# A change to a kernel

A Trainium2 kernel in Tile. Each change is traced through the code before it is run; then its result is given, and at the end why.

## The inputs

From the reference program:

~~~python
D_MODEL = 1024
BATCH = 1
SEQ = 512
DEPTH = 2
DEC_BATCH = 1
DEC_SEQ = 256
PAST_LEN = 128
N_MIXERS = 2
N_ATTN_LAYERS = (DEPTH + 1) // 2
N_CONV_LAYERS = DEPTH // 2
HEAD_DIM = 64
N_HEADS = D_MODEL // HEAD_DIM
N_KV_HEADS = N_HEADS // 4
Q_PER_KV = N_HEADS // N_KV_HEADS
WINDOW = 128
BLOCK = 128
N_BUCKETS = 32
MAX_DISTANCE = 128
CONV_WIDTH = 3
D_FF = 4 * D_MODEL
PLE_DIM = 256
EPS = 1e-6
NEG_INF = -1e30
kernel_name = "hybrid_swa_shortconv_encoder"
_drawn_inputs = setup_inputs
def setup_inputs(seed: int = 0) -> dict:
    key = jax.random.key(seed)
    ks = jax.random.split(key, 20)
    f32 = jnp.float32
    D = D_MODEL
    qkv_w = (N_HEADS + 2 * N_KV_HEADS) * HEAD_DIM
    def nrm(k, shape, scale):
        return jax.random.normal(k, shape, f32) * scale
    return {
        "x_prompt": nrm(ks[0], (BATCH, SEQ, D), 1.0),
        "x_sample": nrm(ks[1], (DEC_BATCH, DEC_SEQ, D), 1.0),
        "p_prompt": nrm(ks[2], (DEPTH, BATCH, SEQ, PLE_DIM), 1.0),
        "p_sample": nrm(ks[3], (DEPTH, DEC_BATCH, DEC_SEQ, PLE_DIM), 1.0),
        "rel_bias": nrm(ks[4], (N_BUCKETS, N_HEADS), 0.3),
        "attn_w_qkv": nrm(ks[5], (N_ATTN_LAYERS, D, qkv_w), D ** -0.5),
        "attn_w_o": nrm(ks[6], (N_ATTN_LAYERS, N_HEADS * HEAD_DIM, D), (N_HEADS * HEAD_DIM) ** -0.5),
        "attn_sink": nrm(ks[7], (N_ATTN_LAYERS, N_HEADS), 0.5),
        "conv_w_in": nrm(ks[8], (N_CONV_LAYERS, D, 3 * D), D ** -0.5),
        "conv_w": nrm(ks[9], (N_CONV_LAYERS, CONV_WIDTH, D), CONV_WIDTH ** -0.5),
        "conv_w_out": nrm(ks[10], (N_CONV_LAYERS, D, D), D ** -0.5),
        "mlp_w_up": nrm(ks[11], (DEPTH, D, D_FF), D ** -0.5),
        "mlp_w_down": nrm(ks[12], (DEPTH, D_FF, D), D_FF ** -0.5),
        "ple_w_gate": nrm(ks[13], (DEPTH, D, D), D ** -0.5),
        "ple_w_proj": nrm(ks[14], (DEPTH, PLE_DIM, D), PLE_DIM ** -0.5),
        "norm_mix": 1.0 + nrm(ks[15], (DEPTH, D), 0.05),
        "norm_mlp": 1.0 + nrm(ks[16], (DEPTH, D), 0.05),
        "norm_ple": 1.0 + nrm(ks[17], (DEPTH, D), 0.05),
        "final_norm": 1.0 + nrm(ks[18], (D,), 0.05),
    }
def setup_inputs(seed=0):
    import zlib
    import numpy as np
    out = dict(_drawn_inputs(seed))
    spreads = {}
    factors = {'attn_sink': 54.835, 'norm_ple': 6.243}
    for name, (base, spread) in spreads.items():
        noise = np.random.default_rng([zlib.crc32(name.encode()), seed]).standard_normal(out[name].shape)
        drawn = base * np.exp(spread * noise) if base else spread * noise
        out[name] = __import__('jax').numpy.asarray(drawn.astype(out[name].dtype))
    for name, factor in factors.items():
        out[name] = (out[name] * factor).astype(out[name].dtype)
    return out
~~~

## The kernel

This version passes the check below. Parts that the changes do not touch are left out, as marked.

~~~python
import itertools
from contextlib import ExitStack
import numpy as np
import concourse.bass as bass
import concourse.tile as tile
from concourse import mybir
from concourse._compat import with_exitstack
from concourse.masks import make_identity
F32 = mybir.dt.float32
F32R = mybir.dt.float32r
AF = mybir.ActivationFunctionType
ALU = mybir.AluOpType
PSUM = bass.MemoryType.PSUM
DRAM = bass.MemoryType.DRAM
P = 128
D = 1024
KB = D // P
SEQS = (512, 256)
T = sum(SEQS)
HEADS, KV, HD = 16, 4, 64
# ... lines 21 to 24 left out
CH = 1024
BM, BS, BO, BT, BL = 1, 3, 1, 2, 5
NA = 1
FG = 4
NG = FF // (FG * P)
H = T // 2
# ... lines 31 to 35 left out
def trunk_kernel(ctx: ExitStack, tc: tile.TileContext, a: dict, out: bass.AP):
# ... lines 37 to 40 left out
    slots = ctx.enter_context(tc.tile_pool(name="slots", bufs=1))
    wp = ctx.enter_context(tc.tile_pool(name="wp", bufs=2))
# ... lines 43 to 49 left out
    def tap(t, m):
        return vec[:, (7 + t) * KB + m : (7 + t) * KB + m + 1]
# ... lines 52 to 60 left out
    def split(hi, lo, src):
        first = act.activation(hi, src, AF.Copy)
        dve.tensor_tensor(lo, src, hi.bitcast(F32), ALU.subtract)
        return first.ins
    def fetch(src):
        raw = wp.tile([P, CH], F32, name="wraw", bufs=3)
        nc.sync.dma_start(raw[:, : src.shape[1]], src)
        return raw
    def weight(src, n, raw=None, tag="w"):
        m = CH if src is None else src.shape[1]
        if raw is None:
            raw = fetch(src)
        pool, bufs = (wp, 2) if tag == "w" else (more, 1)
        hi, lo = (pool.tile([P, CH], F32R, tag=f"{tag}{p}", name=f"{tag}{p}", bufs=bufs) for p in ("hi", "lo"))
        split(hi[:, :m], lo[:, :m], raw[:, :m])
        return blocks(hi[:, :m], n), blocks(lo[:, :m], n)
    BANKS = {"A": 4, "C": 2, "B": 2}
    def bank(tag, name):
        return psum.tile([P, 512], F32, tag=tag, name=name, bufs=BANKS[tag])
# ... lines 80 to 85 left out
    def both(name="mm", tag=None):
        return [t[:, :H] for t in fresh(name, 2, tag)]
    def pieces(ps):
        return [(t, H * i, H * i + H) for i, t in enumerate(ps)]
    def group2(ps, terms, first=True, last=True):
        n = len(terms)
        for i, (wh, wl, xh, xl) in enumerate(terms):
            for j, (w, x) in enumerate(((wh, xh), (wh, xl), (wl, xh))):
                for t, o, e in pieces(ps):
                    pe.matmul(t, lhsT=w, rhs=x[:, o:e], start=first and i == 0 and j == 0, stop=last and i == n - 1 and j == 2)
    def group(ps, terms, tokens=T):
# ... lines 97 to 108 left out
    more = None
    def slot(i, name, dt=F32R, n=T):
        return (slots if i < 32 else more).tile([P, n], dt, tag=f"S{i}", name=name)
    def big(name, dt=F32):
        nonlocal turn
        if more is None:
            return tmp.tile([P, T], dt, tag="t", name=name)
        turn += 1
        return tmp.tile([P, T], dt, tag=f"q{turn % 6}", name=name, bufs=1)
    def terms_of(w, xs, col=0):
        hi, lo = w
        c = slice(col, col + P)
        return [(wh[:, c], wl[:, c], xh, xl) for wh, wl, xh, xl in zip(hi, lo, *xs)]
# ... lines 122 to 124 left out
    class Norm:
        n = T
        def __init__(self, i, name, places, acc, rstd=None):
# ... lines 128 to 130 left out
        def block(self, m, xb):
            g = gain(self.i, m)
            hi, lo = (slot(self.places[8 * p + m], f"xs_{self.name}") for p in range(2))
            self.xs[0].append(hi[:])
            self.xs[1].append(lo[:])
            act.activation(hi[:], xb, AF.Copy, scale=g)
            dve.scalar_tensor_tensor(lo[:], xb, g, hi[:].bitcast(F32), ALU.mult, ALU.subtract)
            self.square(m, xb)
# ... lines 139 to 151 left out
        def acc_parts(self):
            ah, al = self.aside("ah", F32R), self.aside("al", F32R)
            self.last = split(ah, al, self.acc)
            return ah, al
        def table(self):
            if not self.ready:
                with tc.issue_after(self.last):
                    act.preload_act_table_set(EXP_LN)
            self.ready = True
        def sum_squares(self, psum, also=None, parts=None, tag=None):
            n = self.n
            ah, al = parts or self.acc_parts()
            terms = [(ones, ah), (ones, al)]
            if also is not None:
                sq = self.temp("sq")
                dve.tensor_tensor(sq, also, also, ALU.mult)
                terms.append((ones32, sq))
            if more is None:
                t = psum.tile([P, 1024], F32, tag="mm", name="ss")
                out = [(t[:, :512], 0, 512), (t[:, 512:n], 512, n)]
            else:
                out = pieces(both("ss", tag)) if n == T else [(fresh("ss")[:, :n], 0, n)]
            for t, o, e in out:
                for i, (w, z) in enumerate(terms):
                    pe.matmul(t, lhsT=w[:], rhs=z[:, o:e], start=i == 0, stop=i == len(terms) - 1)
            return out
        def rstd(self, psum, ss=None):
            for step in self.rstd_steps(psum, ss):
                step()
            return self.r
        def rstd_steps(self, psum, ss=None):
            n = self.n
            if ss is None:
                ss = self.sum_squares(psum)
# ... lines 186 to 198 left out
                    self.r = stat.tile([P, n], F32, tag="rstd", name=f"rstd_{self.name}")[:]
# ... lines 200 to 204 left out
    class Norm7(Norm):
        def __init__(self, i, name, places, aside, acc, rstd=None):
            super().__init__(i, name, places, acc, rstd)
            self.free, self.x12 = list(places), list(aside)
            self.xs = {k: {} for k in (*QS7.values(), "x12")}
        def place(self):
            return slot(self.free.pop(0), "xs7")
        def block(self, m, xb):
            g = gain(self.i, m)
            if m < KB // 2:
                for j, t in enumerate((self.place(), slot(self.x12.pop(0), "x12"))):
                    src = xb[:, j * H : j * H + H]
                    hi, lo = t[:, :H], t[:, H:]
                    act.activation(hi, src, AF.Copy, scale=g)
                    dve.scalar_tensor_tensor(lo, src, g, hi.bitcast(F32), ALU.mult, ALU.subtract)
                    self.xs[("x11", "x12")[j]][m] = hi, lo
            else:
                hi, lo = self.place(), self.place()
                act.activation(hi[:], xb, AF.Copy, scale=g)
                dve.scalar_tensor_tensor(lo[:], xb, g, hi[:].bitcast(F32), ALU.mult, ALU.subtract)
                for j, k in enumerate(("x21", "x22")):
                    self.xs[k][m - KB // 2] = hi[:, j * H : j * H + H], lo[:, j * H : j * H + H]
            self.square(m, xb)
        def combine(self, m):
            q1, q2 = big("q"), big("q")
            act.activation(q1[:], x(m), AF.Copy, scale=gain(self.i, m))
            act.activation(q2[:], x(m + KB // 2), AF.Copy, scale=gain(self.i, m + KB // 2))
            return Sums(q1, q2, [self.free.pop(0) for _ in range(4)], self.xs, m).steps()
    class Sums:
# ... lines 234 to 246 left out
        def high(self, i):
            t = [slot(self.places[2 * i + p], "t7") for p in range(2)]
            act.activation(t[0][:], (self.q1, self.q2)[i][:], AF.Copy)
            self.keep(t, (("t1", "t3"), ("t4", "t2"))[i])
            self.t = self.t + [t] if i else [t]
        def low(self, i):
            hi, lo = self.t[i]
            dve.tensor_tensor(lo[:], (self.q1, self.q2)[i][:], hi[:].bitcast(F32), ALU.subtract)
        def steps(self):
# ... lines 256 to 282 left out
    class Weights7:
        def __init__(self, src1, src2, plain=False):
# ... lines 285 to 289 left out
        def sums32(self):
            (r1, r2), a = self.raw, self.s[0]
            dve.tensor_tensor(a[:, :512], r1[:, :512], r2[:, :512], ALU.add)
            dve.tensor_tensor(a[:, 512:], a[:, :512], r2[:, 512:], ALU.add)
        def sums14(self):
            (r1, r2), (a, b) = self.raw, self.s
            dve.tensor_tensor(b[:, :512], r2[:, :512], r2[:, 512:], ALU.add)
            dve.tensor_tensor(b[:, 512:], r1[:, 512:], a[:, 512:], ALU.add)
        def high(self, group):
            self.due.add(group)
            names = self.GROUPS[group]
            if group in ("s32", "s14"):
                src = self.s[group == "s14"][:]
            else:
                src = self.raw[group != "direct"][:, CH - 512 * len(names) :]
            n = len(names) * 512
            if group == "s32" or (self.plain and group == "direct"):
                tag = "z"
            else:
                tag = "v" if group == "w22" else None
            if tag is None:
                hi, lo = (wp.tile([P, CH], F32R, name=f"w{p}", bufs=2) for p in ("hi", "lo"))
            else:
                hi, lo = (more.tile([P, n], F32R, tag=f"{tag}{p}", name=f"{tag}{p}", bufs=1) for p in ("hi", "lo"))
            act.activation(hi[:], src, AF.Copy)
            self.parts[group] = hi, lo, src
            for i, k in enumerate(names):
                c = slice(512 * i, 512 * i + 512)
                self.w[k] = hi[:, c], lo[:, c]
        def low(self, group):
            if group not in self.due:
                return
            self.due.remove(group)
            hi, lo, src = self.parts[group]
            dve.tensor_tensor(lo[:], src, hi[:].bitcast(F32), ALU.subtract)
        def split(self, group):
            self.high(group)
            self.low(group)
# ... lines 328 to 334 left out
    def product7(ps, w, key, xs, start, step=P, col=0):
        hi, lo = w.w[key]
        rhs = xs[QS7[key]]
        ks = [(slice(step * i + col, step * i + col + P), rhs[i]) for i in range(512 // step)]
        terms = [(hi[:, c], p) for c, ps_ in ks for p in ps_] + [(lo[:, c], ps_[0]) for c, ps_ in ks]
        for i, (a, b) in enumerate(terms):
            pe.matmul(ps, lhsT=a, rhs=b, start=start and i == 0, stop=i == len(terms) - 1, skip_group_check=True)
    pj = [dram.tile([KB, P, T], F32, name=f"pj{l}") for l in range(2)]
    def mixer_attention():
        s1, s2 = ExitStack(), ExitStack()
        psum = s2.enter_context(tc.tile_pool(name="psK", bufs=3, space=PSUM))
# ... lines 346 to 355 left out
        ET = mybir.EngineType
        order = {ET.Activation, ET.PE, ET.DVE, ET.SP}
        norm = Norm(0, "mix0", range(16, 32), 0)
        xs = norm.xs
# ... lines 360 to 372 left out
        def step(l, m, w, part, tag, vector):
            if tag == "L":
                t = ap.tile([P, T], F32, tag="L", name="pjs", bufs=BL)
            else:
                t = big("pjs")
            for ps, o, e in products(terms_of(w, part, col=m % 4 * P)):
                if vector:
                    dve.tensor_copy(t[:, o:e], ps)
                else:
                    act.activation(t[:, o:e], ps, AF.Copy)
            nc.sync.dma_start(pj[l][m], t[:])
        with tc.manual_schedule(engines=order):
            w0 = wp.tile([P, CH], F32, name="wraw", bufs=3)
# ... lines 386 to 404 left out
            hi = wp.tile([P, CH], F32R, name="whi", bufs=2)
# ... lines 406 to 422 left out
            bp = psum.tile([P, 512], F32, tag="S", name="bp", bufs=2)
# ... lines 424 to 428 left out
            ss = norm.sum_squares(psum)
        with s1:
# ... lines 431 to 485 left out
            def values(n):
# ... lines 487 to 493 left out
                src = ps[:, :256].rearrange("p (g d) -> p g d", g=KV)
# ... lines 495 to 502 left out
            psum = s1.enter_context(tc.tile_pool(name="psA", bufs=BM, space=PSUM))
# ... lines 504 to 507 left out
            def attend(g):
# ... lines 509 to 520 left out
                for s in SEQS:
                    hi_blk = lo_blk + s // P
                    for n in range(lo_blk, hi_blk):
# ... lines 524 to 529 left out
                        for hp in range(2):
                            L = ap.tile([P, 2, 384], F32, tag="L", name="L", bufs=BL)
                            for j in range(2):
                                h = REP * g + 2 * hp + j
                                S = psum.tile([P, 512], F32, tag="S", name="S", bufs=BS)
# ... lines 535 to 566 left out
                        O = psum.tile([P, 512], F32, tag="O", name="O", bufs=BO)
                        for b in range(nk):
# ... lines 569 to 578 left out
                            act.activation(ph[:], pt[:], AF.Copy)
# ... lines 580 to 583 left out
                        act.activation(ot[:], O[64:128, :], AF.Copy)
                        for j in range(2):
                            dst = heads[g][64 * j : 64 * j + 64, :, n * P : (n + 1) * P]
                            top = O[0:64, :].rearrange("p (c j q) -> p c j q", c=2, j=2)[:, :, j, :]
                            bot = ot[:].rearrange("p (c j q) -> p c j q", c=2, j=2)[:, :, j, :]
                            dve.tensor_tensor(dst, top, bot, ALU.add)
# ... lines 590 to 592 left out
            def split_heads(g):
                for i in range(2):
                    hi, lo = (slot(16 + 8 * p + 2 * g + i, "aos") for p in range(2))
                    split(hi[:], lo[:], heads[g][:, i, :])
                    aos[0].append(hi[:])
                    aos[1].append(lo[:])
            def output_part(m, w, col=0):
                for ps, o, e in products(terms_of(w, aos, col=col)):
                    dve.tensor_tensor(xa[m][:, o:e], xa[m][:, o:e], ps, ALU.add)
            def load_part(m0):
                for m in range(m0, m0 + 4):
                    xa[m] = slot(m, "xa", F32)
                    nc.sync.dma_start(xa[m][:], a["x"][m])
            def first_output():
                load_part(0)
                for j in range(2):
                    w = weight(a["w_o0"][j], 4)
                    for i in range(2):
                        output_part(2 * j + i, w, i * P)
            def second_output():
                split_heads(2)
                load_part(4)
                for m in range(4, KB):
                    output_part(m, weight(a["w_o1"][m - 4], 6))
            def keys1():
                keys(1, products(terms_of(weight(a["w_k"][1], KB), xs)))
            def projected():
                w = weight(a["proj"][1, 0], 2)
                for m in range(KB // 2):
                    step(1, m, w, part1, "t", False)
            part1 = [], []
            def inputs1():
                ps = [pair(2 + p, "p1", F32R) for p in range(2)]
                for k in range(2):
                    t = fetch(a["p"][1, :, k, :])
                    split(ps[0][:, k, :], ps[1][:, k, :], t[:, :T])
                    for p in range(2):
                        part1[p].append(ps[p][:, k, :])
            def begin_output():
                for g in range(2):
                    split_heads(g)
            beside = {
                (0, 5): (inputs1, keys1),
                (1, 5): (projected,),
                (2, 5): (begin_output, first_output),
            }
            for g in range(KV - 1):
                for n in range(2):
                    beside[g, 2 + 2 * n] = (lambda c=2 * g + 2 + n: queries(c),)
            for g in range(KV):
                attend(g)
            second_output()
            split_heads(3)
        return xa, aos
    xa, aos = mixer_attention()
    psum = ctx.enter_context(tc.tile_pool(name="ps", bufs=8, space=PSUM))
    more = ctx.enter_context(tc.tile_pool(name="more", bufs=1))
    tmp = ctx.enter_context(tc.tile_pool(name="tmpB", bufs=1))
    pairs = [main.tile([P, 2, T], F32, tag=f"x{j}", name="x") for j in range(KB // 2)]
    def x(m, o=0, n=T):
        return pairs[m // 2][:, m % 2, o : o + n]
    def add(m, ps, src=None):
        src = x(m) if src is None else src
# ... lines 656 to 665 stand in the diff
    def up_chunk(l, u):
        f = 4 * (u // 2) + u % 2
        return Weights7(a["up"][l, f], a["up"][l, f + 2], plain=u < PLAIN[l])
    PLAIN = 2, 2
    def weave(*chains):
        for steps in itertools.zip_longest(*chains):
            for step in steps:
                if step:
                    step()
    def first_chunk(l, norm, early):
        w = []
        def behind(i):
            if i == 4:
                w.append(up_chunk(l, 0))
            if i == 6:
                w[0].split("direct")
            if i == 7:
                w[0].split("second")
            if i % 2 and i // 2 < early:
                weave(norm.combine(i // 2))
        return w, behind
    ET = mybir.EngineType
    def second_inputs(places):
        part = [], []
        ws = []
        def behind(i):
            if i < 2:
                raw = fetch(a["p"][1, :, i, :])
                hi, lo = (slot(places[2 * i + p], "p1") for p in range(2))
                split(hi[:], lo[:], raw[:, :T])
                part[0].append(hi[:])
                part[1].append(lo[:])
            elif i == 3:
                ws.append(weight(a["proj"][1, 1], 2))
            elif i == 5:
                ws.append(up_chunk(0, 0))
            elif i == 7:
                ws[1].split("second")
        def product(m):
            ps = both("pj", "ABCA"[m])
            group2(ps, terms_of(ws[0], part, col=m * P))
            return ps
        return behind, product, ws
    def ahead(norm, product, w, places):
        ps = []
        def copied(m):
            t = slot(places[m], "pjs", F32)
            for f, o, e in pieces(ps[m]):
                act.activation(t[:, o:e], f, AF.Copy)
            nc.sync.dma_start(pj[1][KB // 2 + m], t[:])
        w.split("direct")
        for m in range(KB // 2):
            ps.append(product(m))
            if m > 0:
                copied(m - 1)
        parts = norm.acc_parts()
        norm.table()
        weave(norm.combine(0))
        copied(m)
        weave(norm.combine(1))
        return parts
    def mlp(l, norm, nxt, w, places, early, product=None):
        xs = norm.xs
        r = parts = None
        todo = list(range(early, KB // 2))
        groups = [{k: {} for k in QS7.values()} for _ in range(NG)]
        pend = []
        def rectified(t, src, o, e, op):
            dve.scalar_tensor_tensor(t[:, o:e], src, 0.0, r[:, o:e], op, ALU.mult)
        def squared(t):
            act.activation(t[:], t[:], AF.Square)
        def acts_of(u, y1, y2, rest):
            own = places[7 * (u % 2) : 7 * (u % 2) + 7]
# ... lines 739 to 755 left out
        def late(n=1):
            for _ in range(n):
                if pend:
                    pend.pop(0)()
        def up_plain(u, w, make, then):
# ... lines 761 to 770 left out
            for n, (i, ks, sides) in enumerate(order):
# ... lines 772 to 784 left out
                if n == 0:
                    v = make()
                    if not known and not parts:
                        parts = norm.acc_parts()
# ... lines 789 to 794 left out
                    if product and not known:
                        ss = norm.sum_squares(psum, parts=parts, tag="C")
                elif n == 1:
                    if not product and not known:
                        ss = norm.sum_squares(psum, parts=parts, tag="C")
                    if v.plain and not soon:
                        v.split("direct")
                    steps = [] if known else norm.rstd_steps(psum, ss)
# ... lines 803 to 820 left out
        def up(u, w, make, then):
            first = u == PLAIN[l]
# ... lines 823 to 827 left out
            seven = isinstance(v, Weights7)
# ... lines 829 to 871 left out
        def down(g, h, w, make, then):
            xg = groups[g]
            top, low = ([x(4 * h + 2 * i + s) for s in range(2)] for i in range(2))
# ... lines 875 to 887 left out
            if h == 0:
                late()
            v = make()
            a = [bank("A", "a")[:, :H] for _ in range(2)]
            products(a, "w11", True)
            c = copies("C", a)
            w.split("w22")
            v.sums32()
            b = [bank("B", "b")[:, :H] for _ in range(2)]
            products(b, "s3", True)
            p = big("p")
            for i in range(2):
                act.activation(p[:, i * H : i * H + H], b[i], AF.Copy)
            products(a, "s2", False)
            d = copies("B", a)
            for i in range(2):
                t = low[i].rearrange("p (a n) -> p a n", a=2)
                q = p[:, None, i * H : i * H + H].broadcast_to([P, 2, H])
                dve.tensor_tensor(t, t, q, ALU.subtract)
            v.sums14()
            v.high("s32")
            products(c, "w12", False)
            added(top, 0, c, ALU.add)
            v.high("direct")
            products(a, "s1", False)
            added(low, H, a, ALU.subtract)
            v.low("direct")
            products(d, "w22", False)
            added(low, 0, d, ALU.subtract)
            products(a, "s4", False)
            added(top, H, a, ALU.add)
            return v
        def last_down(chunks, then):
            late(9)
            src = [groups[NG - 1]["whole"][k] for k in ((0, 0), (1, 0), (0, 1), (1, 1))]
            for j in range(KB // 2):
                if j + 1 < KB // 2:
                    chunks.append(then(j + 1))
                ps = [both(), both()]
                ts = [terms_of(chunks[j], [[t[p] for t in src] for p in range(2)], col=i * P) for i in range(2)]
                for i, part in ((0, 0), (1, 0), (0, 1), (1, 1)) if j == 0 else ((0, None), (1, None)):
                    if part is None:
                        group2(ps[i], ts[i])
                    else:
                        group2(ps[i], (ts[i][::2], ts[i][:0:-2])[part], part == 0, part == 1)
                    if part != 0:
                        m = 2 * j + i
                        add(m, ps[i])
                        nxt.block(m, x(m))
        ups = [(up if u >= PLAIN[l] else up_plain, u) for u in range(2 * NG)]
        jobs = ups[:2]
        for g in range(NG - 1):
            jobs += [ups[2 * g + 2], (down, g, 0), (down, g, 1), ups[2 * g + 3]]
        with tc.manual_schedule(engines={ET.Activation, ET.PE, ET.DVE}):
            if product:
                parts = ahead(norm, product, w, places[5:7] + places[12:])
                todo = todo[2:]
            for i, (job, *args) in enumerate(jobs):
                def make():
                    if i + 1 == len(jobs):
                        return None
                    what, *n = jobs[i + 1]
                    if what is not down:
                        return up_chunk(l, *n)
                    k = (KB // 2) * n[0] + 2 * n[1]
                    return Weights7(a_down[k], a_down[k + 1])
                a_down = a["down"][l]
                w = job(*args, w, make, lambda j: weight(a["down"][l, (NG - 1) * (KB // 2) + j], FG))
            last_down(w, lambda j: weight(a["down"][l, (NG - 1) * (KB // 2) + j], FG))
    def gate(w, xs, o, n):
        ts = terms_of(w, [[t[:, o : o + n] for t in p] for p in xs])
        if n == T:
            gp = both("gate")
            group2(gp, ts)
            return pieces(gp)
        gp = fresh("gate")
# ... lines 964 to 970 stand in the diff
            dve.tensor_tensor(t[:, i:e], ps, r[:, o + i : o + e], ALU.mult)
        nxt.gated = act.activation(t[:, :n], t[:, :n], AF.Sigmoid).ins
        dve.tensor_tensor(t[:, :n], pr[:, :n], t[:, :n], ALU.mult)
# ... lines 974 to 985 stand in the diff
        for m in range(KB):
            if m < 2:
                w = weight(a["gate"][1, m], KB)
            else:
                raw, i = fetch(a["gate"][1, m]), m - 2
                most = [slot(full[6 * p + i], "gw")[:] for p in range(2)]
                less = [rest[p][i // 3][:, i % 3 * (CH - T) : (i % 3 + 1) * (CH - T)] for p in range(2)]
                split(*most, raw[:, :T])
                split(*less, raw[:, T:])
                w = tuple(blocks(most[p], T // P) + blocks(less[p], (CH - T) // P) for p in range(2))
            ws.append(w)
        s0, s1 = SEQS
        first, second = Last(0, s0, *finals[0]), Last(s0, s1, *finals[1])
        def product(fin, m):
            return gate(ws[m], norm.xs, fin.o, fin.n)
        def block(fin, m, gp=None):
            return gated(1, m, gp or product(fin, m), r, fin.o, fin.n, fin, prs)
        gps = [product(first, m) for m in range(2)]
        r = norm.rstd(psum)
        for m in range(KB):
            first.square(m, block(first, m, gps[m] if m < 2 else None))
        groups = ((0, 3), (3, 3), (6, 2))
        held = [slot(i, "y", F32)[:, : n * s1].rearrange("p (m n) -> p m n", m=n) for i, (_, n) in zip(ys, groups)]
        y = {m + i: t[:, i, :] for t, (m, n) in zip(held, groups) for i in range(n)}
        outs = [more.tile([P, CH], F32, tag=tag, name="o", bufs=1) for tag in ("sum0", "sum1", "zhi", "zlo")]
        left = list(range(KB))
        adds = []
        def gate_of(m):
            [(ps, _, _)] = product(second, m)
            pr = slot(prs[m % 3], "pr", F32)
            nc.sync.dma_start(pr[:, :s1], pj[1][m, :, s0:])
            t = big("gt")
            dve.tensor_tensor(t[:, :s1], ps, r[:, s0:], ALU.mult)
            second.gated = act.activation(t[:, :s1], t[:, :s1], AF.Sigmoid).ins
            return t, pr
        def added(m, t, pr):
            dve.tensor_tensor(t[:, :s1], pr[:, :s1], t[:, :s1], ALU.mult)
            dve.tensor_tensor(x(m, s0, s1), x(m, s0, s1), t[:, :s1], ALU.add)
        def squared(m):
            if m == 0:
                return act.activation(second.acc, x(m, s0, s1), AF.Square)
            sq = second.temp("sq")
            act.activation(sq, x(m, s0, s1), AF.Square)
            adds.append(lambda: dve.tensor_tensor(second.acc, second.acc, sq, ALU.add))
        def stored(n):
            for _ in range(n):
                i = left.pop(0)
                o = outs[i // 2][:, i % 2 * s0 : i % 2 * s0 + s0]
                dve.scalar_tensor_tensor(o, x(i, 0, s0), gain(6, i), rf, ALU.mult, ALU.mult)
                nc.sync.dma_start(out[i, :, :s0], o)
        ET = mybir.EngineType
        with tc.manual_schedule(engines={ET.Activation, ET.PE, ET.DVE}):
            parts = first.acc_parts()
            for m in range(KB):
                t, pr = gate_of(m)
                if m == 0:
                    ss = first.sum_squares(psum, parts=parts)
                while adds:
                    adds.pop(0)()
                if 2 <= m < 5:
                    stored(2 if m < 4 else 1)
                added(m, t, pr)
                if m == 0:
                    steps = first.rstd_steps(psum, ss)
                    steps.pop(0)()
                if m < KB - 1:
                    squared(m)
                    act.activation(y[m], x(m, s0, s1), AF.Copy, scale=gain(6, m))
                for step in steps:
                    step()
                steps = []
                rf = first.r
                if m == 5:
                    stored(1)
                if m == KB - 2:
                    adds.pop(0)()
                    parts = second.acc_parts()
            second.last = second.gated
            second.table()
            ss = second.sum_squares(psum, also=x(m, s0, s1), parts=parts)
            dve.tensor_scalar(y[m], x(m, s0, s1), gain(6, m), None, ALU.mult)
            stored(1)
            logs, newton, result = second.rstd_steps(psum, ss)
            logs()
            stored(1)
            newton()
            result()
            rf = second.r
# ... lines 1074 to 1128 stand in the diff
    w2 = weight(a["w_o2"], 2, tag="z")
    for i, m in enumerate(PAIRED):
        if i == 1:
            w += [weight(a["w_o0"][3], 4)] * 2
        ps = both()
        if m < KB // 2:
            group2(ps, terms_of(w[m], [p[4:] for p in aos], col=m % 2 * P))
        else:
            group2(ps, terms_of(w2, [p[6:] for p in aos], col=(m - 4) * P))
        add(m, ps, xa[m])
        n1.block(m, x(m))
# ... lines 1140 to 1150 stand in the diff
        n5,
        full=xs1[17:] + act1[:1],
        rest=act1[1:5],
        prs=act1[5:8],
        ys=act1[8:11],
        finals=((act1[11], act1[12]), (act1[13], xs1[16])),
    )
def _t5_onehot():
    steps = np.array([1, 2, 3, 4, 5, 6, 7, 8, 12, 16, 23, 32, 46, 64, 91])
    rel = np.arange(512) - 255
    n = np.abs(rel)
    bucket = np.where(rel > 0, 16, 0) + (n[:, None] >= steps[None, :]).sum(1)
    inside = n <= 128
    onehot = np.zeros((32, 512), np.float32)
    onehot[bucket[inside], np.nonzero(inside)[0]] = 1.0
    mask = np.where(inside, 0.0, NEG).astype(np.float32)[None, :]
    return onehot, mask
def _layout(i):
    c = np.ascontiguousarray
    f = {k: np.asarray(v) for k, v in i.items()}
    def cols(w):
        k, m = w.shape
        return c(w.reshape(k // P, P, m // P, P).transpose(2, 1, 0, 3).reshape(m // P, P, k))
    def rows(w, n, step):
        k, m = w.shape
        g = k // (n * P)
        return c(
            w.reshape(g, n, P, m // step, step).transpose(0, 3, 2, 1, 4).reshape(g * (m // step), P, n * step)
        )
    qkv, wo = f["attn_w_qkv"][0], f["attn_w_o"][0]
    x = np.concatenate([f["x_prompt"][0].T, f["x_sample"][0].T], 1)
# ... lines 1182 to 1187 left out
    return {
# ... lines 1189 to 1198 left out
        "w_o0": rows(wo[:, :512], 4, 256),
        "w_o1": cols(wo[:768, 512:]),
        "w_o2": rows(wo[768:, 512:], 2, 512)[0],
        "w_in": cols(f["conv_w_in"][0]),
        "w_out": cols(f["conv_w_out"][0]),
        "up": c(np.stack([cols(w) for w in f["mlp_w_up"]])),
# ... lines 1205 to 1208 left out
def kernel(**inputs):
# ... lines 1210 to 1213 left out
    for name, v in _layout(inputs).items():
        arrays[f"in_{name}"] = v
        args[name] = nc.dram_tensor(f"in_{name}", v.shape, mybir.dt.from_np(v.dtype), kind="ExternalInput").ap()
    out = nc.dram_tensor("out", (KB, P, T), F32, kind="ExternalOutput").ap()
# ... lines 1218 to 1221 left out
    s0 = SEQS[0]
    return np.ascontiguousarray(y[:, :s0].T)[None], np.ascontiguousarray(y[:, s0:].T)[None]
~~~

## The check

Each version is built for the chip and then run in the instruction-level simulator with its race detector on. The run must end, and the outputs must be finite and agree with the reference within bounds. A version can fail by a data race, a semaphore race, a deadlock, NaN or inf, wrong values, a read of memory that it has not written, or a refusal by the build. The simulator fills memory that was never written with NaN and refuses most reads of bytes that still belong to an earlier tile. Tile gives a tile its slot at its first write; tiles of one tag take their slots in the order in which the code first writes them, while other ready work may be reordered; a deadlock over slots is found when the kernel is built.

## Change 1, to the kernel above

~~~diff
--- before.py
+++ after.py
@@ -656,10 +656,11 @@
         for t, o, e in pieces(ps):
             dve.tensor_tensor(x(m)[:, o:e], src[:, o:e], t, ALU.add)
     PAIRED = [m + i for m in range(KB // 2) for i in (0, KB // 2)]
-    def project_add(w, src, norm, behind):
+    def project_add(w, src, norm, behind, first):
         for i, m in enumerate(PAIRED):
             ps = both()
-            group2(ps, terms_of(weight(w[m], KB), src))
+            ts = terms_of(first if i == 0 else weight(w[m], KB), src)
+            group2(ps, [ts[k] for k in (*PAIRED[:6], *PAIRED[:5:-1])])
             add(m, ps)
             norm.block(m, x(m))
             behind(i)
@@ -964,7 +965,7 @@
         group(gp, ts, n)
         return [(gp[:, :n], 0, n)]
     def gated(l, m, gp, r, o, n, nxt, places):
-        pr = slot(places[m % 3], "pr", F32)
+        pr = places(m) if callable(places) else slot(places[m % 3], "pr", F32)
         nc.sync.dma_start(pr[:, :n], pj[l][m, :, o : o + n])
         t = big("gt")
         for ps, i, e in gp:
@@ -974,12 +975,15 @@
         xb = x(m, o, n)
         dve.tensor_tensor(xb, xb, t[:, :n], ALU.add)
         return xb
-    def ple(norm, nxt, places):
+    def ple(norm, nxt, behind):
+        def place(m):
+            return more.tile([P, CH], F32, tag=("sum0", "sum1", "zhi")[PAIRED.index(m) % 3], name="pr", bufs=1)
         r = None
-        for m in range(KB):
+        for i, m in enumerate(PAIRED):
             gp = gate(weight(a["gate"][0, m], KB), norm.xs, 0, T)
             r = norm.rstd(psum) if r is None else r
-            nxt.block(m, gated(0, m, gp, r, 0, T, nxt, places))
+            nxt.block(m, gated(0, m, gp, r, 0, T, nxt, place))
+            behind(i)
     def last_ple(norm, full, rest, prs, ys, finals):
         rest = [[slot(rest[2 * p + i], "gwr") for i in range(2)] for p in range(2)]
         ws = []
@@ -1074,55 +1078,207 @@
             for yb, (m, n) in zip(held, groups):
                 dve.tensor_tensor(yb, yb, rf[:, None, :].broadcast_to([P, n, s1]), ALU.mult)
                 nc.sync.dma_start(out[m : m + n, :, s0:].rearrange("m p t -> p m t"), yb)
-    def mixer_conv(norm, nxt, places, held, behind):
-        ys = [], []
-        r = None
+    def conv_weights(kind, p, plain=False):
+        f = (KB, 2 * KB, 0)[kind] + p
+        return Weights7(a["w_in"][f], a["w_in"][f + KB // 2], plain)
+    def conv_head(norm):
+        w = []
+        def behind(i):
+            if i in (1, 3):
+                weave(norm.combine(i // 2))
+            if i == 4:
+                w.append(conv_weights(0, 0, True))
+            if i == 6:
+                w[0].split("direct")
+            if i == 7:
+                w[0].split("second")
+        return w, behind
+    def mixer_conv(norm, w, held, finals, places, outs):
+        xs = norm.xs
+        s0, s1 = SEQS
         Z = T + 3
-        for m in range(KB):
-            cp = both("c")
-            group2(cp, terms_of(weight(a["w_in"][KB + m], KB), norm.xs))
-            up = both("u")
-            group2(up, terms_of(weight(a["w_in"][2 * KB + m], KB), norm.xs))
-            if r is None:
-                r = norm.rstd(psum)
-                r2 = slot(held[4], "rstd2", F32)
-                act.activation(r2[:], r, AF.Square)
-            c = big("c")
-            for t, o, e in pieces(cp):
-                dve.tensor_tensor(c[:, o:e], t, r2[:, o:e], ALU.mult)
-            z = slot(held[m % 2], "z", F32, Z)
-            y = slot(held[2 + m % 2], "y", F32, Z)
-            s0, s1 = SEQS
+        z, y = ([slot(held[2 * j + i], "zy"[j], F32, Z) for i in range(2)] for j in range(2))
+        r2 = slot(held[4], "rstd2", F32)
+        for i in range(2):
             for o in (0, s0 + 1, T + 2):
-                nc.gpsimd.memset(z[:, o : o + 1], 0.0)
-            for o, e in ((0, H), (H, s0), (s0, T)):
-                k, i = 1 + (o >= s0), o // H
-                dve.tensor_tensor(z[:, o + k : e + k], c[:, o:e], up[i][:, o - i * H : e - i * H], ALU.mult)
-            n = T + 1
-            dve.tensor_scalar(y[:, :n], z[:, 0:n], tap(0, m), None, ALU.mult)
-            dve.scalar_tensor_tensor(y[:, :n], z[:, 1 : 1 + n], tap(1, m), y[:, :n], ALU.mult, ALU.add)
-            dve.scalar_tensor_tensor(y[:, :n], z[:, 2 : 2 + n], tap(2, m), y[:, :n], ALU.mult, ALU.add)
-            bp = both("b")
-            group2(bp, terms_of(weight(a["w_in"][m], KB), norm.xs))
-            b = big("b")
-            for t, o, e in pieces(bp):
-                dve.tensor_tensor(b[:, o:e], t, r[:, o:e], ALU.mult)
-            dve.tensor_tensor(b[:, :s0], b[:, :s0], y[:, :s0], ALU.mult)
-            dve.tensor_tensor(b[:, s0:], b[:, s0:], y[:, s0 + 1 : n], ALU.mult)
-            hi, lo = (slot(places[8 * p + m], "ys") for p in range(2))
-            split(hi[:], lo[:], b[:])
-            ys[0].append(hi[:])
-            ys[1].append(lo[:])
-        project_add(a["w_out"], ys, nxt, behind)
+                nc.gpsimd.memset(z[i][:, o : o + 1], 0.0)
+        jobs = [(kind, p) for p in range(KB // 2) for kind in range(3)]
+        pend, kept, done = [], {}, {}
+        ys = [None] * KB, [None] * KB
+        parts_of = iter(places)
+        def late(n=1):
+            for _ in range(n):
+                if pend:
+                    pend.pop(0)()
+        def split_out(m):
+            hi, lo = (slot(next(parts_of), "ys") for _ in range(2))
+            split(hi[:], lo[:], done.pop(m)[:])
+            ys[0][m], ys[1][m] = hi[:], lo[:]
+        def taps(i, p):
+            m, n = p + i * (KB // 2), T + 1
+            yr = []
+            def second(t):
+                dve.scalar_tensor_tensor(y[i][:, :n], z[i][:, t : t + n], tap(t, m), y[i][:, :n], ALU.mult, ALU.add)
+            def times():
+                yr.append(big("yr"))
+                kept["yr", i] = yr[0]
+                dve.tensor_tensor(yr[0][:, :s0], y[i][:, :s0], r[:, :s0], ALU.mult)
+            return [
+                lambda: act.activation(y[i][:, :n], z[i][:, 0:n], AF.Copy, scale=tap(0, m)),
+                lambda: second(1),
+                lambda: second(2),
+                times,
+                lambda: dve.tensor_tensor(yr[0][:, s0:], y[i][:, s0 + 1 : n], r[:, s0:], ALU.mult),
+            ]
+        def zpart(i, src, o, e, at=0):
+            k = 1 + (o >= s0)
+            dve.tensor_tensor(z[i][:, o + k : e + k], kept["c", i][:, o:e], src[:, o - at : e - at], ALU.mult)
+        def top(kind, p, ps, o):
+            if kind == 0:
+                if o == 0:
+                    kept["c", 0] = big("c1")
+                dve.tensor_tensor(kept["c", 0][:, o : o + H], ps, r2[:, o : o + H], ALU.mult)
+            elif kind == 1:
+                for f, e in ((0, H),) if o == 0 else ((H, s0), (s0, T)):
+                    zpart(0, ps, f, e, o)
+                if o:
+                    pend.extend(taps(0, p))
+            else:
+                if o == 0:
+                    t = big("b1") if p == KB // 2 - 1 else slot(finals.pop(0), "b", F32)
+                    done[p] = t
+                t = done[p]
+                dve.tensor_tensor(t[:, o : o + H], ps, kept["yr", 0][:, o : o + H], ALU.mult)
+        def low(kind, p, ps, q, o):
+            if o:
+                kept["low"] = big("low")
+            t = kept["low"]
+            dve.tensor_tensor(t[:, o : o + H], ps, q, ALU.add)
+            if o:
+                return
+            if kind == 0:
+                kept["c", 1] = t
+                dve.tensor_tensor(t[:], t[:], r2[:], ALU.mult)
+            elif kind == 1:
+                zpart(1, t, 0, s0)
+                zpart(1, t, s0, T)
+                pend.extend(taps(1, p))
+            else:
+                f = big("b2") if p == KB // 2 - 1 else slot(finals.pop(0), "b", F32)
+                dve.scalar_tensor_tensor(f[:], t[:], -1.0, kept["yr", 1][:], ALU.mult, ALU.mult)
+                done[p + KB // 2] = f
+        def plain(w, v):
+            ps = [both(f"c{i + 1}", "BC"[i]) for i in range(2)]
+            for n, (i, ks) in enumerate([(i, ks) for i in range(2) for ks in ((0, 6), (6, 8))]):
+                for k in range(*ks):
+                    m, h = PAIRED[k] % (KB // 2), PAIRED[k] // (KB // 2)
+                    c = slice(P * m, P * m + P)
+                    hi, lo = w.w[f"w{i + 1}{h + 1}"]
+                    for j, (wt, part) in enumerate(((hi, 0), (hi, 1), (lo, 0))):
+                        for o in range(2):
+                            pe.matmul(
+                                ps[i][o],
+                                lhsT=wt[:, c],
+                                rhs=xs[f"x{h + 1}{1 + o}"][m][part],
+                                start=k == 0 and j == 0,
+                                stop=k == KB - 1 and j == 2,
+                            )
+                if n == 0:
+                    parts = norm.acc_parts()
+                    norm.table()
+                    weave(norm.combine(2))
+                elif n == 1:
+                    ss = norm.sum_squares(psum, parts=parts, tag="A")
+                    steps = norm.rstd_steps(psum, ss)
+                    steps[0]()
+                    weave(norm.combine(3), [v.sums32, v.sums14, lambda: v.split("direct")])
+                    for step in steps[1:]:
+                        step()
+                    act.activation(r2[:], norm.r, AF.Square)
+                elif n == 2:
+                    v.split("s32")
+                    kept["c", 0], kept["c", 1] = big("c1"), big("c2")
+                    for o in range(2):
+                        c = slice(H * o, H * o + H)
+                        dve.tensor_tensor(kept["c", 0][:, c], ps[0][o], r2[:, c], ALU.mult)
+                else:
+                    for o in range(2):
+                        c = slice(H * o, H * o + H)
+                        dve.scalar_tensor_tensor(kept["c", 1][:, c], ps[1][o], -1.0, r2[:, c], ALU.mult, ALU.mult)
+            return norm.r
+        def seven(kind, p, w, v, first, last):
+            w.low("s32")
+            w.split("s14")
+            late()
+            a = bank("A", "a")[:, :H]
+            product7(a, w, "w11", xs, True)
+            late()
+            c = bank("A" if first else "C", "c")[:, :H]
+            act.activation(c, a, AF.Copy)
+            late()
+            w.split("w22")
+            late()
+            b = bank("A" if first else "B", "b")[:, :H]
+            product7(b, w, "s3", xs, True)
+            q = big("p")[:, :H]
+            act.activation(q, b, AF.Copy)
+            late(2)
+            if v:
+                v.sums32()
+            product7(a, w, "s2", xs, False)
+            d = bank("B", "d")[:, :H]
+            act.activation(d, a, AF.Copy)
+            late(2)
+            if v:
+                v.sums14()
+                v.high("s32")
+            late(len(pend))
+            product7(c, w, "w12", xs, False)
+            if v:
+                v.high("direct")
+            top(kind, p, c, 0)
+            product7(a, w, "s1", xs, False)
+            low(kind, p, a, q, H)
+            if v:
+                v.low("direct")
+            if last:
+                for m in list(done):
+                    if m != p:
+                        split_out(m)
+            product7(d, w, "w22", xs, False)
+            low(kind, p, d, q, 0)
+            product7(a, w, "s4", xs, False)
+            top(kind, p, a, H)
+        ET = mybir.EngineType
+        with tc.manual_schedule(engines={ET.Activation, ET.PE, ET.DVE}):
+            for i, (kind, p) in enumerate(jobs):
+                v = conv_weights(*jobs[i + 1]) if i + 1 < len(jobs) else None
+                if i == 0:
+                    r = plain(w, v)
+                else:
+                    if v is None:
+                        wo = weight(a["w_out"][PAIRED[0]], KB)
+                    seven(kind, p, w, v, i == 1, v is None)
+                w = v
+            split_out(KB - 1)
+            split_out(KB // 2 - 1)
+        project_add(a["w_out"], ys, *outs, first=wo)
     class Last(Norm):
         def __init__(self, o, n, acc, rstd):
             self.o, self.n = o, n
             super().__init__(6, f"final{o}", (), acc, rstd)
     xs0 = [*range(32, 42), *range(8, 15), *range(7), *range(16, 20)]
     act0 = [7, *range(20, 24), 28, 29, *range(24, 28), 15, 30, 31]
-    held = xs0[17:] + act0 + [xs0[16]]
-    xs1 = held[:20] + xs0[:8]
-    act1 = xs0[8:15] + held[20:] + [xs0[15]]
+    rest = xs0[17:] + act0
+    old = xs0[:16]
+    xs3, aside3 = rest[:20] + old[:8], rest[20:24]
+    held = old[8:13]
+    finals = old[13:] + rest[20:23]
+    parts = [rest[23], xs0[16], rest[24], finals[0], finals[1], xs3[0], xs3[7], finals[2]]
+    parts += [xs3[14], finals[3], xs3[17], finals[4], xs3[3], xs3[4], xs3[10], xs3[11]]
+    others = [i for i in rest + old if i not in parts]
+    xs1 = others[:20] + parts[:8]
+    act1 = parts[8:15] + others[20:] + parts[15:]
     n1 = Norm7(2, "mlp0", xs0, act0[7:11], act0[11])
     behind, product, w0 = second_inputs(xs0[24:])
     w = [weight(a["w_o0"][2], 4)] * 2
@@ -1140,11 +1296,12 @@
         behind(i)
     n2 = Norm(4, "ple0", xs0[:16], xs0[16])
     mlp(0, n1, n2, w0[1], act0, 0, product)
-    n3 = Norm(1, "mix1", xs0[17:] + act0[:5], act0[5])
-    ple(n2, n3, act0[6:9])
+    n3 = Norm7(1, "mix1", xs3, aside3, rest[24])
+    wc, behind = conv_head(n3)
+    ple(n2, n3, behind)
     n4 = Norm7(3, "mlp1", xs1, act1[7:11], act1[11])
     w1, behind = first_chunk(1, n4, 2)
-    mixer_conv(n3, n4, xs0[:16], act0[9:14], behind)
+    mixer_conv(n3, wc[0], held, finals[:], parts, (n4, behind))
     n5 = Norm(5, "ple1", xs1[:16], xs1[16])
     mlp(1, n4, n5, w1[0], act1, 2)
     last_ple(
~~~

### Trace

1. Hunks in order.
   - `project_add`: gains `first`; terms reordered by `PAIRED`; tag `w` weights.
   - `gated`: `places` may be a callable.
   - `ple`: `pr` moves to `more` tags `sum0`, `sum1`, `zhi`; order `PAIRED`; calls `behind`.
   - `conv_weights`, `conv_head`: `Weights7` chunks of `w_in`, plus `combine`.
   - `mixer_conv`: twelve jobs, a plain one then eleven `seven`; banks A/B/C, tags `q0..q5`, slots `z`, `y`, `rstd2`, `b`, `ys`, weight tags `whi/wlo`, `zhi/zlo`, `vhi/vlo`, `wraw`.
   - Slot lists: `rest`, `old`, `xs3`, `aside3`, `held`, `finals`, `parts`, `xs1`, `act1`.
   - Calls: `Norm7` for n3, then `ple` and `mixer_conv` with the new arguments.

2. Slot lists. `xs0[:16]` is 32..41, 8..13, and `xs0[16]` is 14. `rest` has 25 entries: 0..6, 16..19, 7, 20..23, 28, 29, 24..27, 15, 30, 31. `xs3` has 20+8 = 28 entries. `Norm7.block` pops 4·1+4·2 = 12 and four `combine` calls pop 16, total 28. During `ple`, `combine(0)` and `combine(1)` bring the pops to 20, all from `rest`. The `old` slots of `xs3`, still feeding the gates of n2, are taken only in `plain`. The count agrees.

3. Do `finals` overwrite live data? They are 11, 12, 13, 26, 27, 15. Slots 26, 27 and 15 are `aside3[:3]`, the x12 tiles. `self.xs = {k: {} for k in (*QS7.values(), "x12")}` lists x12 apart from the QS7 values, and `product7` reads only `xs[QS7[key]]`. So x12 is read only in `plain`, before the first pop, which comes at i=2.

4. `parts` is 30, 14, 31, 11, 12, 0, 16, 13, 22, 26, 29, 27, 3, 4, 19, 7. In the last job `done` holds m = 0, 4, 1, 5, 2, 6, 3. Output 0 reads slot 11 and writes 30/14; output 4 reads 12 and writes 31/11; output 1 reads 13 and writes 12/0; output 5 reads 26 and writes 16/13; output 2 reads 27 and writes 22/26; output 6 reads 15 and writes 29/27. Each reused final was read by an earlier split. Slots 0, 16, 22 and 29 are x11 tiles. The QS7 table is left out, but the printed w11 product, the natural reader of x11, is already issued.

5. Rotation of `big`, six tags. Plain: c1=0, c2=1. i=1: p=2, low=3. i=2: yr1=4, p=5, yr0=6 (tag 0), low=7 (tag 1). c1 and c2 had their last reads in `zpart` at i=1. The last job makes yr1, p, yr0, b1, low, b2, which are six distinct tags. No live tile is evicted.

6. Signs. `plain` stores c1 as −ps·r2. `low` yields a+q and d+q, where `down` subtracts those amounts, so it is the negated product. Kind 1 multiplies two negatives; kind 2 multiplies by −1.0. Both outputs come out positive. The values agree.

7. PSUM copies. `act.activation(c, a, AF.Copy)` is followed by w12 with start=False. The Trainium skill's PSUM page says such a matmul adds onto engine-written data only where the written bit is set. Printed earlier products write columns 0..H of these tags' banks, and `down` uses the same sequence with C and B. Tenants from before the printed lines cannot be traced fully; no contradiction shows.

8. `ple` and tag z. At i=5, `pr` has index 5%3=2, tag `zhi`. At i=6 `w[0].split("direct")` is plain and takes `zhi`, after the i=5 multiply that reads `pr`. That wait points backwards. At n==2 `v.split("s32")` needs `zhi` again; the w11/w12 matmuls of i=0 in `plain` are already issued by then.

9. `wraw`, 3 bufs. In a middle trip (i=5) w holds two raws, and v takes the third buffer and w's raw0. raw0's readers (sums32, sums14, direct high and low) ran at i=4. The next chunk needs w's raw1, whose last reader is `w.split("w22")`, run inside job i=5. Ordered.

10. `whi`, 2 bufs. `weight` makes tag `whi` in `wp`; `Weights7.high` makes `wp.tile(..., name="whi", bufs=2)` when tag is None, that is for direct, second and s14. The line in `fetch` and the one for `w0` likewise share storage by the name `wraw`, so the name serves as tag. w11 and w12 must come from direct, since `seven` relies on only s32, s14, w22 and direct.
   - Middle trip i=5: live at entry are w.direct and the previous s14. `w.split("s14")` takes the slot of the previous s14, whose last reader, s4 of i=4, is already issued. Then v.direct takes w.direct's slot after w12. It closes.

11. Last trip, i=11. Before `seven`, the added `wo = weight(a["w_out"][PAIRED[0]], KB)` runs. Its `split` writes a new `whi`, taking the slot of job 10's s14, and `wo` stays live until `project_add` reads it as `first`. The other slot holds w.direct of job 11, written by `v.high("direct")` at i=10 and still to be read by w11 and w12.

12. What then happens at `w.split("s14")`, the second call in `seven`? Its `act.activation(hi[:], src, AF.Copy)` needs a third `whi`. `wo` cannot leave, so it must wait for w.direct, which is released only after `product7(c, w, "w12", xs, False)`. That product accumulates into c, written by `act.activation(c, a, AF.Copy)`. That copy stands after the s14 activation in code, and `tc.manual_schedule(engines={ET.Activation, ET.PE, ET.DVE})` keeps Activation in code order.
   - The cycle is: s14 high (ACT) waits for w12 (PE); w12 waits for the c copy (ACT); the c copy stands behind s14 high.

13. Could another line break it? `wo` has its first write before s14, so it does take the slot. s14 gets neither tag z nor v: the condition names only s32, plain direct and w22. Both `whi` creators state bufs=2. `wlo` has the same shape: `w.low` of s14 on DVE waits for w.direct's lo, also read by w12. Nothing breaks the cycle.

14. Remaining places. In `project_add`, `first` avoids a second fetch. The term permutation `(*PAIRED[:6], *PAIRED[:5:-1])` is 0,4,1,5,2,6,7,3, all eight once, and it leaves m=7 and m=3, split last, to the end. The sum is unchanged.

15. Weighing. Slots, signs, big rotation and raws close on the printed lines. The one finding is the `whi` cycle in the last conv job. It holds under the forced ACT and PE orders and needs no timing, so it is met when the kernel is built. Residual doubt lies in the left-out `GROUPS` table and in the name serving as tag. The forecast is a deadlock over slots.

Verdict before the run: it deadlocks (chance of passing: 6 in 100).

### Result

The version deadlocked.

~~~text
DeadlockException: Deadlock detected!
Tile whi_10393 (needed by I-10395, InstActivation from kernel.py::314) is waiting for a slot of tag 'whi' (without tag= or offset=, a tile's tag is its name) of pool 'wp' (bufs=2); all of that tag's slots are held by whi_10338, whi_10388.
Tile wraw_10755 (needed by I-10756, InstDMACopy from kernel.py::67) is waiting for a slot of tag 'wraw' (without tag= or offset=, a tile's tag is its name) of pool 'wp' (bufs=3); all of that tag's slots are held by wraw_10262, wraw_10607, wraw_10688.
If the tiles on a line above must be live at the same time, raise bufs= for their tag or give some of them another tag.
  line 1375, in kernel: with tile.TileContext(nc) as tc:
~~~

## Trying a fix

Steps 11 to 13 found this fault: likely `whi_10338` is the direct part of job 11, `whi_10388` is `wo`, and `whi_10393` is s14. The repair must first write `wo` after w12 is issued; the `last` branch of `seven` still prefetches it before w22. The `wraw` line follows from the stall.

~~~diff
--- before.py
+++ after.py
@@ -1243,4 +1243,5 @@
                 v.low("direct")
             if last:
+                kept["wo"] = weight(a["w_out"][PAIRED[0]], KB)
                 for m in list(done):
                     if m != p:
@@ -1257,11 +1258,9 @@
                     r = plain(w, v)
                 else:
-                    if v is None:
-                        wo = weight(a["w_out"][PAIRED[0]], KB)
                     seven(kind, p, w, v, i == 1, v is None)
                 w = v
             split_out(KB - 1)
             split_out(KB // 2 - 1)
-        project_add(a["w_out"], ys, *outs, first=wo)
+        project_add(a["w_out"], ys, *outs, first=kept["wo"])
     class Last(Norm):
         def __init__(self, o, n, acc, rstd):
~~~

The s14 split takes the slot of job 10's s14, and `wo` takes that of the direct part once w12 is issued, as `v.high("direct")` does in middle jobs. `wlo` follows the same order. The two raws of job 11 and that of `wo` make three. No tile is added. What remains is a fault the deadlock hid, in the slots of `xs1` and `act1`, in left-out tables or in the values; that weighs moderately. Chance of passing: 85 in 100.

The patched version was refused by the build.

~~~text
ValueError: Slice must be None, int, slice, DynSlice, or RuntimeValue
  line 1375, in kernel: trunk_kernel(tc, args, out)
  line 1303, in trunk_kernel: mixer_conv(n3, wc[0], held, finals[:], parts, (n4, behind))
  line 1260, in mixer_conv: seven(kind, p, w, v, i == 1, v is None)
  line 1245, in seven: kept["wo"] = weight(a["w_out"][PAIRED[0]], KB)
~~~

### A second try, on top of the first

The run shows that the first patch fell short: it put a new error into the code, and the build was refused while the kernel was still being traced, so the slot order has not been tested. The message names the added line `kept["wo"] = weight(a["w_out"][PAIRED[0]], KB)` in `seven`. There `a` is not the dictionary of inputs: `seven` binds it earlier with `a = bank("A", "a")[:, :H]`, so `a["w_out"]` slices a PSUM view with a string. In `mixer_conv` itself nothing rebinds `a`; the line that the patch moved used to stand there. The repair has to look up the weights outside `seven` under another name and leave the `weight` call after w12. The call `project_add(a["w_out"], ...)` stands in `mixer_conv` and is sound.

~~~diff
--- before.py
+++ after.py
@@ -1096,4 +1096,5 @@
     def mixer_conv(norm, w, held, finals, places, outs):
         xs = norm.xs
+        w_out = a["w_out"]
         s0, s1 = SEQS
         Z = T + 3
@@ -1243,5 +1244,5 @@
                 v.low("direct")
             if last:
-                kept["wo"] = weight(a["w_out"][PAIRED[0]], KB)
+                kept["wo"] = weight(w_out[PAIRED[0]], KB)
                 for m in list(done):
                     if m != p:
~~~

`w_out` is bound in `mixer_conv`, where `a` still holds the inputs, and `seven` reads it without a clash; `weight`, `PAIRED`, `KB` and `kept` are not rebound there. The order of slots stays as in the first try: s14 after job 10's s14, `wo` after w12. What remains is a fault that the deadlock hid, in the later slot lists or the values. Chance of passing: 86 in 100.

The patched version passed the check.

The run confirms that the `whi` cycle is gone and that the outputs agree; the patched version was not run on a chip. The patch cures the fault but gives up the split of `wo` ahead of job 11. Too strong: "must first write `wo` after w12" (behind the c copy would break the printed cycle; not run), and "has to look up" (renaming the bank serves too). "The `wraw` line follows" is likely, and three raws rests on left-out lines.

## Why change 1 failed

Under The check, a tile gets its slot at its first write, so a tile fetched ahead may take the slot that a write on an engine kept in code order needs, while the release waits, here through the tensor engine, for work that stands behind that write. Before the change, `weight(w[m], KB)` was called where its product was issued. The second fault, brought in by the first patch, has a Python rule: a name assigned in a function without `nonlocal`, as `a` in `seven`, hides the outer one.

On a chip. The build stops while the instructions are being ordered, so no program exists and nothing reaches a chip.

The trace in hindsight. The forecast was right, by the real cause; steps 11 and 12 decided it. Step 13 is false in "`wlo` has the same shape". DVE's s14 low would wait for w12, but w12 waits for a copy on Activation, which does not wait for that DVE write, so `wlo` alone closes no cycle in the printed lines (not run alone). Its "Both `whi` creators" leaves out a third printed one, in `mixer_attention`, which states bufs=2 as well and does not touch the cycle. Step 6 names the wrong tile: the negated one is `kept["c", 1]`, made as `big("c2")`, while `big("c1")` holds +ps·r2; its conclusion on the signs stands. The slot lists in 2 to 4, the six tags in 5 and the order in 14 recount correctly. The result settles the doubt that 15 kept about step 10, whether a name serves as tag, since the message says that it does. Steps 4, 10 and 13 leaned on the left-out `GROUPS` and `QS7`; step 7 stayed partly untraced, and the patched version, which passes, keeps those lines.

To carry over. When a tile's first write is moved ahead of work on engines that keep code order, count the live tiles of its tag at each later first write, and check whether the release needed waits, directly or through other engines, for anything that stands behind that write on its engine. When a line is moved into another function, check that its names still mean the same there.
